# A vector-engine block transpose over the RMS row buffer, placed in the up-projection loop after the token scales

A Trainium2 kernel in raw Bass, reviewed for correctness before it was run.

## The reference

~~~python
import jax, jax.numpy as jnp
from jax import lax
import numpy as np
D_MODEL = 2048
BATCH = 1
SEQ = 512
DEPTH = 1
CHUNK = 64
HEAD_DIM = 64
EPS = 1e-5
A_Q_HEADS = 16
A_KV_HEADS = 4
A_GROUP = A_Q_HEADS // A_KV_HEADS
A_WINDOW = 128
A_PREV_CHUNKS = A_WINDOW // CHUNK - 1
A_WIDTH = A_Q_HEADS * HEAD_DIM
A_KV_WIDTH = A_KV_HEADS * HEAD_DIM
B_HEADS = 16
B_PREV_CHUNKS = 8
B_REL_CLIP = 256
B_WIDTH = B_HEADS * HEAD_DIM
IN_WIDTH = A_WIDTH + 2 * A_KV_WIDTH + 3 * B_WIDTH
D_FF = 4 * D_MODEL
NEG_INF = -1e30
kernel_name = "gated_chunk_hybrid_swa_relbias_encoder"
def rms_norm(x, g):
    xf = x.astype(jnp.float32)
    y = xf * lax.rsqrt(jnp.mean(xf * xf, axis=-1, keepdims=True) + EPS)
    return (y * g.astype(jnp.float32)).astype(x.dtype)
def gather_band(k, n_prev):
    b, s, h, d = k.shape
    nc = s // CHUNK
    kc = k.reshape(b, nc, CHUNK, h, d)
    kp = jnp.pad(kc, ((0, 0), (n_prev, 0), (0, 0), (0, 0), (0, 0)))
    band = jnp.stack([kp[:, j:j + nc] for j in range(n_prev + 1)], axis=2)
    return band.reshape(b, nc, (n_prev + 1) * CHUNK, h, d)
def band_valid(nc, n_prev):
    c = np.arange(nc)[:, None]
    j = np.arange((n_prev + 1) * CHUNK)[None, :]
    return jnp.asarray(c - n_prev + j // CHUNK >= 0)
def band_rel(n_prev):
    i = np.arange(CHUNK)[:, None]
    j = np.arange((n_prev + 1) * CHUNK)[None, :]
    return n_prev * CHUNK + i - j
def chunk_band_attention(q, k, v, n_prev, bias, sinks):
    b, s, hk, g, dh = q.shape
    nc = s // CHUNK
    kw = (n_prev + 1) * CHUNK
    qc = q.reshape(b, nc, CHUNK, hk, g, dh)
    kb = gather_band(k, n_prev)
    vb = gather_band(v, n_prev)
    sc = jnp.einsum('bnqhgd,bnkhd->bnhgqk', qc, kb).astype(jnp.float32) * (dh ** -0.5) + bias
    valid = band_valid(nc, n_prev)[None, :, None, None, None, :]
    sc = jnp.where(valid, sc, NEG_INF)
    if sinks is not None:
        sink = jnp.broadcast_to(sinks.astype(jnp.float32)[None, None, :, :, None, None],
                                sc.shape[:-1] + (1,))
        p = jax.nn.softmax(jnp.concatenate([sc, sink], axis=-1), axis=-1)[..., :kw]
    else:
        p = jax.nn.softmax(sc, axis=-1)
    o = jnp.einsum('bnhgqk,bnkhd->bnqhgd', p.astype(v.dtype), vb)
    return o.reshape(b, s, hk * g * dh)
def alibi_bias():
    slopes = (2.0 ** (-8.0 * np.arange(1, A_Q_HEADS + 1) / A_Q_HEADS)).astype(np.float32)
    dist = np.abs(band_rel(A_PREV_CHUNKS)).astype(np.float32)
    bias = -slopes.reshape(A_KV_HEADS, A_GROUP)[:, :, None, None] * dist[None, None]
    return jnp.asarray(bias)
def rel_pos_bias(table):
    idx = np.clip(band_rel(B_PREV_CHUNKS), -B_REL_CLIP, B_REL_CLIP) + B_REL_CLIP
    return table.astype(jnp.float32)[:, idx][:, None]
def setup_inputs(seed: int = 0) -> dict:
    key = jax.random.key(seed)
    ks = jax.random.split(key, 16)
    f32 = jnp.float32
    def w(k, shape, fan_in):
        return jax.random.normal(k, shape, f32) * (fan_in ** -0.5)
    return {
        "x": jax.random.normal(ks[0], (BATCH, SEQ, D_MODEL), f32),
        "norm_mix_g": 1.0 + 0.05 * jax.random.normal(ks[1], (DEPTH, D_MODEL), f32),
        "w_in": w(ks[2], (DEPTH, D_MODEL, IN_WIDTH), D_MODEL),
        "a_sinks": 0.5 * jax.random.normal(ks[3], (DEPTH, A_KV_HEADS, A_GROUP), f32),
        "b_rel_bias": 0.1 * jax.random.normal(ks[4], (DEPTH, B_HEADS, 2 * B_REL_CLIP + 1), f32),
        "w_branch_a": w(ks[5], (DEPTH, A_WIDTH, D_MODEL), A_WIDTH),
        "w_branch_b": w(ks[6], (DEPTH, B_WIDTH, D_MODEL), B_WIDTH),
        "w_gate": w(ks[7], (DEPTH, D_MODEL, 2 * D_MODEL), D_MODEL),
        "w_out": w(ks[8], (DEPTH, D_MODEL, D_MODEL), D_MODEL),
        "norm_mlp_g": 1.0 + 0.05 * jax.random.normal(ks[9], (DEPTH, D_MODEL), f32),
        "w_mlp_in": w(ks[10], (DEPTH, D_MODEL, D_FF), D_MODEL),
        "w_mlp_out": w(ks[11], (DEPTH, D_FF, D_MODEL), D_FF),
        "norm_final_g": 1.0 + 0.05 * jax.random.normal(ks[12], (D_MODEL,), f32),
    }
def reference(x, norm_mix_g, w_in, a_sinks, b_rel_bias, w_branch_a, w_branch_b, w_gate,
              w_out, norm_mlp_g, w_mlp_in, w_mlp_out, norm_final_g):
    b, s, _ = x.shape
    bias_a = alibi_bias()
    h = x
    for l in range(DEPTH):
        xn = rms_norm(h, norm_mix_g[l])
        proj = xn @ w_in[l]
        o1 = A_WIDTH
        o2 = o1 + A_KV_WIDTH
        o3 = o2 + A_KV_WIDTH
        o4 = o3 + B_WIDTH
        o5 = o4 + B_WIDTH
        q_a = proj[..., :o1].reshape(b, s, A_KV_HEADS, A_GROUP, HEAD_DIM)
        k_a = proj[..., o1:o2].reshape(b, s, A_KV_HEADS, HEAD_DIM)
        v_a = proj[..., o2:o3].reshape(b, s, A_KV_HEADS, HEAD_DIM)
        q_b = proj[..., o3:o4].reshape(b, s, B_HEADS, 1, HEAD_DIM)
        k_b = proj[..., o4:o5].reshape(b, s, B_HEADS, HEAD_DIM)
        v_b = proj[..., o5:].reshape(b, s, B_HEADS, HEAD_DIM)
        att_a = chunk_band_attention(q_a, k_a, v_a, A_PREV_CHUNKS, bias_a, a_sinks[l])
        att_b = chunk_band_attention(q_b, k_b, v_b, B_PREV_CHUNKS,
                                     rel_pos_bias(b_rel_bias[l]), None)
        y_a = att_a @ w_branch_a[l]
        y_b = att_b @ w_branch_b[l]
        gates = jax.nn.sigmoid(xn @ w_gate[l])
        merged = gates[..., :D_MODEL] * y_a + gates[..., D_MODEL:] * y_b
        h = h + merged @ w_out[l]
        hn = rms_norm(h, norm_mlp_g[l])
        u = jnp.square(jax.nn.relu(hn @ w_mlp_in[l]))
        h = h + u @ w_mlp_out[l]
    return rms_norm(h, norm_final_g)
_drawn_inputs = setup_inputs
def setup_inputs(seed=0):
    import zlib
    import numpy as np
    out = dict(_drawn_inputs(seed))
    spreads = {}
    factors = {'norm_mix_g': 4.055, 'a_sinks': 52.776, 'b_rel_bias': 8.0, 'norm_mlp_g': 2.921}
    for name, (base, spread) in spreads.items():
        noise = np.random.default_rng([zlib.crc32(name.encode()), seed]).standard_normal(out[name].shape)
        drawn = base * np.exp(spread * noise) if base else spread * noise
        out[name] = __import__('jax').numpy.asarray(drawn.astype(out[name].dtype))
    for name, factor in factors.items():
        out[name] = (out[name] * factor).astype(out[name].dtype)
    return out
~~~

## The kernel before

This version passed the check below.

Parts that the change does not touch are left out, as marked.

~~~python
from contextlib import ExitStack
import numpy as np
import concourse.bass as bass
from concourse import mybir
F32 = mybir.dt.float32
F32R = mybir.dt.float32r
ALU = mybir.AluOpType
ACT = mybir.ActivationFunctionType
AX = mybir.AxisListType
P = 128
D = 2048
SEQ = 512
CHUNK = 64
DH = 64
A_HEADS, A_KV, B_HEADS = 16, 4, 16
HEADS = A_HEADS + B_HEADS
A_WIDTH, A_KVW, B_WIDTH = A_HEADS * DH, A_KV * DH, B_HEADS * DH
REL = 256
D_FF = 4 * D
EPS = 1e-5
MASKED = -1e30
LOWEST = -3.0e38
KB = D // P
TT = SEQ // P
CB = 256
KU = 4
QC = 512
LAND, SPLIT = 4, 2
KP = KB // 2
FORMS = 7
SUBS = D_FF // CB
UP_UNITS = 4 * SUBS
IN_TURN = ((0, 0), (0, 1), (1, 0), (1, 1), (0, 2), (0, 3), (1, 2), (1, 3))
UP_ORDER = (list(IN_TURN) + [(s, v) for s in range(2, SUBS - 2) for v in range(4)]
            + [(SUBS - 2 + s, v) for s, v in IN_TURN])
UP_END = len(IN_TURN)
UP_FORM = (0, 3, 5, 1, 4, 2, 6)
CHUNKS = SUBS // 4
STEPS = 2 * CHUNKS
PIECES = 2 * FORMS
RING, RAW_SLOTS, FORM_SLOTS = 4, 12, 10
QUARTERS = (0, 2, 1, 3)
X2_AT = ((0, 7), (1, 3), (1, 7), (2, 3))
BLOCK_OF, SUM_OF = {0: 0, 3: 3, 5: 2}, {1: 0, 4: 1, 2: 2, 6: 3}
FORM_ORDER = (6, 1, 4, 0, 2, 3, 5)
FORMS_AT = {7: (6,), 8: (1,), 10: (4,), 11: (0,), 12: (2,), 13: (3, 5)}
ADDED = (None, (1, 1, 0), (0, 1, 1), (0, 0, 0), (1, 1, 1), (0, 1, 0), (1, 0, 0))
STRIP = 512
REL_ROW = 640
BLOCKS = ([("k", "a", 0), ("q", "a", 0), ("v", "a", 0), ("q", "a", 1), ("k", "b", 0), ("q", "a", 2),
# ... lines 51 to 57 left out
SCORES_AT = [13 + 2 * k for k in range(16)] + [46, 48, 51, 53, 56, 59, 62, 65, 68, 71, 74, 76, 78, 81, 83, 85]
TURN_AT = [n + 1 for n in SCORES_AT]
PV_AT = [n + 2 for n in SCORES_AT]
# ... lines 61 to 97 left out
PV_BANK = 7
PROBS = sum(n for _, n, _, _, _ in head_tiles(HEADS - 1))
def build(nc, x, w_in, a_sinks, b_rel_bias, w_branch_a, w_branch_b, w_gate, w_out,
          norm_final_g, x_features, norm_gains, identity_in, alibi_in, up_units, up_ends, down_blocks, out):
    rel_rows = nc.dram_tensor("rel_rows", (B_HEADS, REL_ROW), F32, kind="Internal").ap()
    hidden_rows = nc.dram_tensor("hidden_rows", (CHUNKS, 4, P, 4, CB), F32, kind="Internal").ap()
    up_totals = nc.dram_tensor("up_totals", (2, 4, P, UP_END, CB), F32, kind="Internal").ap()
    down_totals = nc.dram_tensor("down_totals", (CHUNKS, 2, 4, P, 4, QC), F32, kind="Internal").ap()
# ... lines 106 to 112 left out
    with ExitStack() as ctx:
        def sb(name, shape, dt=F32, into=ctx):
            return into.enter_context(nc.sbuf_tensor(name, shape, dt))
        def sem(name):
            return ctx.enter_context(nc.semaphore(name))
        bank = ctx.enter_context(nc.psum_tensor("bank", [P, 8, 512], F32))
# ... lines 119 to 127 left out
        scale = sb("scale", [P, 2, TT])
        rms_row = sb("rms_row", [P, SEQ])
        mixers = ExitStack()
        landing = sb("landing", [P, LAND, 1024], F32, mixers)
# ... lines 132 to 318 left out
        tile_added = sem("tile_added")
        block_raw = sem("block_raw")
        form_summed = sem("form_summed")
        form_hi_done = sem("form_hi_done")
# ... lines 323 to 355 left out
        NBR = D // CB
        SQUARED_X = 4 * 2
        SQUARED_H = 4 * TT
        WARM_UP = 16
        SPREAD_BANK = 6
# ... lines 361 to 527 left out
        def _(act):
# ... lines 529 to 545 left out
            def rms_to_all():
                act.wait_ge(row_made, 1)
                nc.scalar.activation(rms_row[:], bank[:, SPREAD_BANK, :], ACT.Copy).then_inc(row_ready, 1)
            def evacuate(c):
                kind, mixer, i = BLOCKS[c]
# ... lines 551 to 809 left out
        def _(dve):
# ... lines 811 to 843 left out
            def by_token(blocks):
                return rms_row[:].unsqueeze(1).broadcast_to([P, blocks, SEQ])
            def scale_block(c):
                kind, mixer, i = BLOCKS[c]
# ... lines 848 to 866 left out
                else:
                    r = (i % 2) * DH
                    for hh in range(4):
                        src = bank[(hh % 2) * DH:(hh % 2 + 1) * DH, 2 * (c % 2) + hh // 2, :]
                        ins = nc.vector.scalar_tensor_tensor(
                            out=scaled[r:r + DH, hh, :], in0=src, scalar=DH ** -0.5,
                            in1=rms_row[r:r + DH, :], op0=ALU.mult, op1=ALU.mult)
                ins.then_inc(scaled_ready, 1)
            def block_lo(c):
# ... lines 876 to 1005 left out
                    attended(HEADS - 1)
                    scale_block(N_BLOCKS1 - 1)
                dve.wait_ge(at_hi_done, g + 1)
                nc.vector.tensor_tensor(at_lo[:, 2 * g:2 * g + 2, :], feat[:, 2 * g:2 * g + 2, :],
                                        at_hi[:, 2 * g:2 * g + 2, :].bitcast(F32), ALU.subtract)\
                    .then_inc(at_lo_done, 1)
            def scaled_a(b, s, nb):
                dve.wait_ge(unit_used, 4 * b + 2)
                dve.wait_ge(gate_ready, 2 * nb + 2)
                nc.vector.tensor_tensor(feat[:, bass.ds(2 * nb, 2), :], gate[:, s, 0], bank[:, 0:2, :], ALU.mult)\
                    .then_inc(branch_a, 1)
            def merge_b(b, s, nb):
                dve.wait_ge(unit_used, 4 * b + 4)
                nc.vector.tensor_tensor(gate[:, s, 1], gate[:, s, 1], bank[:, 2:4, :], ALU.mult)\
                    .then_inc(branch_b, 1)
                dve.wait_ge(branch_a, nb + 1)
                dve.wait_ge(branch_b, nb + 1)
                nc.vector.tensor_tensor(feat[:, bass.ds(2 * nb, 2), :], feat[:, bass.ds(2 * nb, 2), :],
                                        gate[:, s, 1], ALU.add).then_inc(merged, 1)
            def gate_logits(b, s, m, nb):
                dve.wait_ge(unit_used, 4 * b + 4)
                dve.wait_ge(merged, nb - 1)
                nc.vector.tensor_tensor(gate[:, s, m], bank[:, 2 * m:2 * m + 2, :], by_token(2), ALU.mult)\
                    .then_inc(scaled_ready, 1)
            with dve.Fori(0, LOOP2) as i:
                for j in range(2):
                    b = i * PER2 + (B2 + 3 * j)
                    nb = i * 2 + j
                    if j == 1:
                        split(b, 0)
                        split(b, 1)
                        gate_logits(b - 1, 0, 1, nb + 1)
                    split(b, 2)
                    split(b, 3)
                    scaled_a(b, j, nb)
                    split(b + 1, 0)
                    split(b + 1, 1)
                    merge_b(b, j, nb)
                    split(b + 1, 2)
                    split(b + 1, 3)
                    split(b + 2, 0)
                    split(b + 2, 1)
                    gate_logits(b + 1, j, 0, nb + 2)
                    split(b + 2, 2)
                    split(b + 2, 3)
                split(i * PER2 + (B2 + PER2), 0)
                split(i * PER2 + (B2 + PER2), 1)
                gate_logits(i * PER2 + (B2 + PER2 - 1), 1, 1, i * 2 + 3)
            def merged_part(nb):
                dve.wait_ge(merged_hi, nb + 1)
                nc.vector.tensor_tensor(xn_lo[:, 2 * nb:2 * nb + 2, :], feat[:, 2 * nb:2 * nb + 2, :],
                                        xn_hi[:, 2 * nb:2 * nb + 2, :].bitcast(F32), ALU.subtract)\
                    .then_inc(merged_lo, 1)
            merged_part(0)
            split(B2_END, 2)
            merged_part(1)
            split(B2_END, 3)
            scaled_a(B2_END, 0, NBR - 2)
            merged_part(2)
            for u in range(4):
                split(B2_END + 1, u)
                if u == 1:
                    merge_b(B2_END, 0, NBR - 2)
                if u == 3:
                    scaled_a(B2_END + 1, 1, NBR - 1)
                merged_part(3 + u)
            def residual(i):
                cols = slice(QUARTERS[i] * QC, (QUARTERS[i] + 1) * QC)
                dve.wait_ge(x2_landed[QUARTERS[i]], 16)
                for t in range(TT):
                    if t < TT - 1:
                        dve.wait_ge(tile_done, (TT - 1) * i + t + 1)
                    else:
                        dve.wait_ge(unit_used, 4 * (B3 + 2 * i) + 8)
                    nc.vector.tensor_tensor(x_tok[:, t, cols], x_tok[:, t, cols], bank[:, quad_of(i) + t, :],
                                            ALU.add).then_inc(tile_added, 1)
            def form_block(n):
                i = 4 * QUARTERS[n // 4] + n % 4
                slots = slice(0, 8, 7) if i < KP else slice(3, 7, 3)
                dve.wait_ge(turned, n + 1)
                nc.vector.scalar_tensor_tensor(
                    out=form_raw[i % KP][:, slots, :],
                    in0=bank[:, quad_of(n // 4) + n % 4, :].rearrange("p (h n) -> p h n", h=2),
                    scalar=gains[:, 1, i:i + 1], in1=rms_row[:].rearrange("p (h n) -> p h n", h=2),
                    op0=ALU.mult, op1=ALU.mult).then_inc(block_raw, 1)
            def form_sums(k0, k1, before):
                dve.wait_ge(block_raw, 12 + k1)
                dve.wait_ge(form_summed, 5)
                def form(f):
                    return form_raw_b[:, k0:k1, f, :]
                nc.vector.tensor_tensor(form(1), form(7), form(6), ALU.subtract).then_inc(form_summed, 1)
                nc.vector.scalar_tensor_tensor(out=form(2), in0=form(4), scalar=-1.0, in1=form(6), op0=ALU.mult,
                                               op1=ALU.subtract).then_inc(form_summed, 1)
                dve.wait_ge(form_summed, before + 2)
                nc.vector.tensor_tensor(form(5), form(3), form(2), ALU.add).then_inc(form_summed, 1)
            def form_low(kp):
                dve.wait_ge(form_hi_done, kp + 1)
                nc.vector.tensor_tensor(form_lo[kp], form_raw[kp][:, 0:FORMS, :], form_hi[kp].bitcast(F32),
                                        ALU.subtract).then_inc(form_lo_done, 1)
            for i in range(4):
                for u in range(8):
                    split(B3 + 2 * i + u // 4, u % 4)
                    if i == 0 and u == 1:
                        merge_b(B2_END + 1, 1, NBR - 1)
                        merged_part(NBR - 1)
                    if i > 0 and u == 1:
                        residual(i - 1)
                    if i > 0 and u in (5, 6):
                        for k in (0, 1):
                            form_block(4 * (i - 1) + 2 * (u - 5) + k)
                    if i == 3 and u in (3, 4, 5, 7):
                        form_low((3, 4, 5, 7).index(u))
            def up_sums(n):
                dve.wait_ge(up_landed[n % 3], up_landings(n))
                raw = up_raw[n % 3]
                nc.vector.tensor_tensor(raw[:, 4:6, :], raw[:, 1:4:2, :], raw[:, 0:1, :].broadcast_to([P, 2, CB]), ALU.add)\
                    .then_inc(up_summed, 1)
                before = 3 * (n - UP_END)
                dve.wait_ge(up_summed, before + 1)
                nc.vector.tensor_tensor(raw[:, 6, :], raw[:, 4, :], raw[:, 3, :], ALU.add).then_inc(up_summed, 1)
                dve.wait_ge(up_summed, before + 2)
                nc.vector.tensor_tensor(raw[:, 7, :], raw[:, 6, :], raw[:, 2, :], ALU.add).then_inc(up_summed, 1)
            def up_low(n):
                dve.wait_ge(up_hi_done, n + 1)
                nc.vector.tensor_tensor(up_lo[n % 2], up_raw[n % 3][:, 1:8, :], up_hi[n % 2].bitcast(F32),
                                        ALU.subtract).then_inc(up_lo_done, 1)
            def mixed_products(s):
                done = 5 * s
                dve.wait_ge(up_used, up_place(s, 3) + 1)
                dve.wait_ge(first_copied, s + 1)
                if s:
                    dve.wait_ge(hidden_ready, s)
                q1 = first_term[:, s % 2:s % 2 + 1, :].broadcast_to([P, 2, CB])
                fifth, seventh = up_products(s, 3, 4), up_products(s, 4, 5)
                nc.vector.tensor_tensor(mix[:, 0:5:4, :], up_products(s, 1, 6, 4), q1, ALU.add).then_inc(mixed, 1)
                dve.wait_ge(mixed, done + 1)
                nc.vector.tensor_tensor(mix[:, 5:6, :], fifth, mix[:, 4:5, :], ALU.subtract).then_inc(mixed, 1)
                nc.vector.tensor_tensor(mix[:, 6:7, :], seventh, mix[:, 4:5, :], ALU.add).then_inc(mixed, 1)
                dve.wait_ge(mixed, done + 3)
                nc.vector.tensor_tensor(mix[:, 1:3, :], up_products(s, 2, 7, 4), mix[:, 5:7, :], ALU.add)\
                    .then_inc(mixed, 1)
            def fourth_block(s):
                nc.vector.tensor_tensor(mix[:, 3:4, :], up_products(s, 3, 4), mix[:, 6:7, :], ALU.subtract)\
                    .then_inc(mixed, 1)
            def hidden(s):
                dve.wait_ge(mixed, 5 * s + 5)
                if s:
                    dve.wait_ge(hidden_stored, 16 * s)
                nc.vector.scalar_tensor_tensor(out=hidden_out[:], in0=mix[:, 0:4, :], scalar=0.0, in1=mix[:, 0:4, :],
                                               op0=ALU.max, op1=ALU.mult).then_inc(hidden_ready, 1)
            def token_scales():
                dve.wait_ge(squared, SQUARED_X + SQUARED_H)
                total, v, both, square = (stat[:, k, :] for k in (0, 1, 2, 4))
                first_rms = stat[:, 5, :]
                step(nc.vector.tensor_reduce(total, squares[:], AX.X, ALU.add))
                step(nc.vector.tensor_scalar(v, total, 1.0 / D, EPS, ALU.mult, ALU.add))
                step(nc.vector.tensor_tensor(square, first_rms, first_rms, ALU.mult))
                step(nc.vector.tensor_tensor(both, square, v, ALU.mult))
                step(nc.vector.reciprocal(scale[:, 0, :], both))
                nc.vector.tensor_scalar(scale[:, 1, :], scale[:, 0, :], -1.0, None, ALU.mult).then_inc(scale_ready, 1)
            up_low(0)
            residual(3)
            up_low(1)
            for k in range(12, 16):
                form_block(k)
            def first_block_sum(f):
                k = places[0]
                if f == 1:
                    dve.wait_ge(blocks_landed[2], 16)
                    dve.wait_ge(blocks_landed[3], 16)
                    a, b = token_block[:], raw_form[k[6]]
                elif f == 2:
                    dve.wait_ge(blocks_landed[0], 16)
                    dve.wait_ge(block_summed, 1)
                    a, b = raw_form[k[1]], raw_form[k[0]]
                elif f == 4:
                    a, b = raw_form[k[0]], token_block[:]
                else:
                    dve.wait_ge(blocks_landed[1], 16)
                    dve.wait_ge(block_summed, 2)
                    a, b = raw_form[k[3]], raw_form[k[2]]
                nc.vector.tensor_tensor(raw_form[k[f]], a, b, ALU.add if f == 5 else ALU.subtract).then_inc(block_summed, 1)
            for n in range(2, UP_UNITS):
                if n == UP_UNITS - 1:
                    first_block_sum(1)
                    mixed_products(SUBS - 2)
                up_low(n)
                if n == 2:
                    form_sums(0, 2, 5)
                    form_sums(2, 4, 8)
                if n in (3, 4):
                    for kp in (2 * n - 2, 2 * n - 1):
                        form_low(kp)
                if UP_ORDER[n - 2][1] == 3 and n < UP_UNITS - 1:
                    mixed_products(UP_ORDER[n - 2][0])
                if n > 2 and UP_ORDER[n - 3][1] == 3:
                    fourth_block(UP_ORDER[n - 3][0])
                    hidden(UP_ORDER[n - 3][0])
                if n == 28:
                    token_scales()
                if not summed_in_dram(min(n + 2, UP_UNITS - 1)):
                    up_sums(n + 2)
            def form_split_lo(c, f):
                dve.wait_ge(split_form_hi, form_count(c, f))
                dve.wait_ge(block_summed, 4 * c + (3, 2, 4, 4, 3, 4, 1)[f])
                k = places[c][f]
                nc.vector.tensor_tensor(split_form[k][:, 0], raw_form[k], split_form[k][:, 1].bitcast(F32),
                                        ALU.subtract).then_inc(split_form_lo, 1)
            def piece_low(i):
                dve.wait_ge(piece_hi, i + 1)
                part = ring[i % RING]
                nc.vector.tensor_tensor(part[:, 1, :], raw_of(i), part[:, 0, :].bitcast(F32), ALU.subtract)\
                    .then_inc(piece_lo, 1)
            def add_product(m, j):
                n = m % 2
                dve.wait_ge(piece_used, PIECES * m + 2 * j + 2)
                if m == 0 and j == 1:
                    dve.wait_ge(tile_added, 4 * TT)
                    dve.wait_ge(scale_ready, 1)
                if j in (4, 5):
                    dve.wait_ge(evacuated, PIECES * m + 2 * (j - 3) + 2)
                elif m >= 2:
                    dve.wait_ge(evacuated, PIECES * (m - 1))
                if m >= STEPS - 2 and j == 1:
                    dve.wait_ge(corrected, 6 * (m - STEPS + 3))
                for t in range(2):
                    src = bank[:, down_bank(m, j) + t, :]
                    if j == 0 and m < 2:
                        ins = nc.vector.tensor_copy(first_sum[:, n, t, :], src)
                    elif j == 0:
                        ins = nc.vector.tensor_tensor(first_sum[:, n, t, :], first_sum[:, n, t, :], src, ALU.add)
                    else:
                        row, half, minus = ADDED[j]
                        dst = x_tok[:, 2 * row + t, half * D // 2 + n * QC:half * D // 2 + (n + 1) * QC]
                        ins = nc.vector.scalar_tensor_tensor(
                            out=dst, in0=src, scalar=scale[:, minus, 2 * row + t:2 * row + t + 1], in1=dst,
                            op0=ALU.mult, op1=ALU.add)
                    ins.then_inc(evacuated, 1)
            def add_first_sum(m):
                n = m % 2
                dve.wait_ge(evacuated, PIECES * m + 2)
                for row, half, minus in ((0, 1, 1), (1, 0, 0), (1, 1, 1)):
                    for t in range(2):
                        dst = x_tok[:, 2 * row + t, half * D // 2 + n * QC:half * D // 2 + (n + 1) * QC]
                        nc.vector.scalar_tensor_tensor(
                            out=dst, in0=first_sum[:, n, t, :], scalar=scale[:, minus, 2 * row + t:2 * row + t + 1],
                            in1=dst, op0=ALU.mult, op1=ALU.add).then_inc(corrected, 1)
            def times_gain(q, t0, t1, count):
                dve.wait_ge(squared, SQUARED_X + SQUARED_H + count)
                h = x_tok[:, t0:t1, q * QC:(q + 1) * QC]
                gain = gain_row[:, q * QC:(q + 1) * QC].unsqueeze(1).broadcast_to([P, t1 - t0, QC])
                nc.vector.tensor_tensor(h, h, gain, ALU.mult).then_inc(gained, 1)
            for i in range(PIECES * STEPS):
                m, p = i // PIECES, i % PIECES
                if i == 0:
                    fourth_block(SUBS - 2)
                    first_block_sum(2)
                    first_block_sum(4)
                    form_split_lo(0, 0)
                elif i == 1:
                    hidden(SUBS - 2)
                    form_split_lo(0, 1)
                elif m == 0 and p >= 6 and p % 2 == 0:
                    form_split_lo(0, p // 2)
                piece_low(i)
                if i == 1:
                    mixed_products(SUBS - 1)
                    fourth_block(SUBS - 1)
                elif i == 3:
                    first_block_sum(5)
                    form_split_lo(0, 2)
                elif i == 6:
                    hidden(SUBS - 1)
                if i % 2 == 0 and i >= 4:
                    g = i // 2 - 2
                    add_product(g // FORMS, g % FORMS)
                    if g % FORMS == 0 and g // FORMS >= STEPS - 2:
                        add_first_sum(g // FORMS)
                if m % 2 == 1 and m < STEPS - 1:
                    for f in FORMS_AT.get(p, ()):
                        form_split_lo(m // 2 + 1, f)
                if m == STEPS - 1 and p == 7:
                    dve.wait_ge(gain3_landed, 16)
                    times_gain(0, 0, TT, 4)
                if m == STEPS - 1 and p == 9:
                    times_gain(2, 0, TT, 8)
            def final_scale(t, done, last):
                c = stat[:, 5, t:t + 1]
                whole, end = x_tok[:, t, done * QC:(done + 1) * QC], x_tok[:, t, last * QC:(last + 1) * QC]
                nc.vector.tensor_scalar(whole, whole, c, None, ALU.mult)
                nc.vector.scalar_tensor_tensor(out=end, in0=end, scalar=c, in1=gain_row[:, last * QC:(last + 1) * QC],
                                               op0=ALU.mult, op1=ALU.mult).then_inc(dve_scaled, 1)
            times_gain(1, 0, 2, 10)
            add_product(STEPS - 1, 5)
            times_gain(3, 2, 4, 12)
            inverse_rms(0, 2, SQUARED_X + SQUARED_H + 14, 2)
            dve.wait_ge(gained, 2)
            final_scale(0, 2, 3)
            add_product(STEPS - 1, 6)
            final_scale(1, 2, 3)
            inverse_rms(2, 4, SQUARED_X + SQUARED_H + 16, 3)
            dve.wait_ge(evacuated, PIECES * STEPS)
            final_scale(2, 0, 1)
            final_scale(3, 0, 1)
        @block.gpsimd
        def _(pool):
            def add(out, a, b):
                return nc.gpsimd.tensor_tensor(out, a, b, ALU.add)
            def subtract(out, a, b):
                return nc.gpsimd.tensor_tensor(out, a, b, ALU.subtract)
            def form_sums():
                pool.wait_ge(block_raw, 8)
                def form(f):
                    return form_raw_a[:, :, f, :]
                subtract(form(1), form(7), form(6)).then_inc(form_summed, 1)
                subtract(form(4), form(0), form(7)).then_inc(form_summed, 1)
                pool.wait_ge(form_summed, 1)
                subtract(form(2), form(1), form(0)).then_inc(form_summed, 1)
                pool.wait_ge(form_summed, 3)
                add(form(5), form(3), form(2)).then_inc(form_summed, 1)
                pool.wait_ge(block_raw, 12)
                subtract(form_raw_b[:, :, 4, :], form_raw_b[:, :, 0, :], form_raw_b[:, :, 7, :]).then_inc(form_summed, 1)
            def totals(m, part):
                if m < 2:
                    blocks, sums = up_ends[m], up_totals[m]
                else:
                    step = m - 2
                    blocks, sums = down_blocks[step // 2, step % 2], down_totals[step // 2, step % 2]
                def copied(src, dst):
                    pool.dma_start(dst, src).then_inc(totals_copied, 16)
                def added(src, dst):
                    pool.dma_start(dst, src, accum_op=ALU.add, max_dma_last_dim=8192).then_inc(totals_added, 16)
                if part == 0:
                    copied(blocks[0], sums[0])
                    copied(blocks[1], sums[1])
                elif part == 1:
                    pool.wait_ge(totals_copied, 16 * (4 * m + 2))
                    added(blocks[1], sums[0])
                    added(blocks[2], sums[1])
                elif part == 2:
                    pool.wait_ge(totals_added, 16 * (4 * m + 2))
                    copied(sums[0], sums[2])
                elif part == 3:
                    pool.wait_ge(totals_copied, 16 * (4 * m + 3))
                    added(blocks[2], sums[2])
                elif part == 4:
                    pool.wait_ge(totals_added, 16 * (4 * m + 3))
                    copied(sums[2], sums[3])
                else:
                    pool.wait_ge(totals_copied, 16 * (4 * m + 4))
                    added(blocks[3], sums[3])
            for m in range(2 + STEPS):
                pool.wait_ge(unit_used, 12 + 8 * m if m < 10 else 84 + 10 * (m - 9))
                for part in range(6):
                    totals(m, part)
            form_sums()
            def block_sum(c, f):
                k = places[c]
                if f == 1:
                    pool.wait_ge(blocks_landed[2], 16 * c + 16)
                    pool.wait_ge(blocks_landed[3], 16 * c + 16)
                    ins = subtract(raw_form[k[1]], token_block[:], raw_form[k[6]])
                elif f == 2:
                    pool.wait_ge(blocks_landed[0], 16 * c + 16)
                    pool.wait_ge(block_summed, 4 * c + 1)
                    ins = subtract(raw_form[k[2]], raw_form[k[1]], raw_form[k[0]])
                elif f == 4:
                    ins = subtract(raw_form[k[4]], raw_form[k[0]], token_block[:])
                else:
                    pool.wait_ge(blocks_landed[1], 16 * c + 16)
                    pool.wait_ge(block_summed, 4 * c + 2)
                    ins = add(raw_form[k[5]], raw_form[k[3]], raw_form[k[2]])
                ins.then_inc(block_summed, 1)
            def next_sum(m, f, products):
                if m % 2 == 1 and m < STEPS - 1:
                    pool.wait_ge(piece_used, PIECES * m + 2 * products)
                    block_sum(m // 2 + 1, f)
            for m in range(STEPS):
                for products, f in enumerate((1, 2, 4, 5)):
                    next_sum(m, f, products + 1)
        @block.tensor
        def _(pe):
            def product(dst, a_hi, a_lo, b_hi, b_lo, start, stop, **kw):
                nc.tensor.matmul(dst, a_hi, b_hi, start=start, stop=False, **kw)
                nc.tensor.matmul(dst, a_hi, b_lo, start=False, stop=False, **kw)
                return nc.tensor.matmul(dst, a_lo, b_hi, start=False, stop=stop, **kw)
            def turn(i, k):
                for t in range(TT):
                    ins = nc.tensor.transpose(bank[:, quad_of(i) + k, t * P:(t + 1) * P],
                                              x_tok[:, t, QUARTERS[i] * QC + k * P:QUARTERS[i] * QC + (k + 1) * P],
                                              identity[:])
                ins.then_inc(turned, 1)
            def spread_rms():
                pe.wait_ge(ones_ready, 1)
                pe.wait_ge(diagonal_ready, 1)
                nc.tensor.matmul(bank[:, SPREAD_BANK, :], ones, rms_diagonal.rearrange("p t n -> p (t n)"),
                                 start=True, stop=True).then_inc(row_made, 1)
            def first_block():
                for u in range(KU):
                    if u == 0:
                        pe.wait_ge(start_lo, 1)
# ... lines 1407 to 1543 left out
            def quarter(i):
                for u in range(8):
# ... lines 1546 to 1549 left out
                    for k in range(2):
                        kb = 2 * u + k
                        for t in range(TT):
                            if kb == 0 and t == 0 and i < 2:
                                pe.wait_ge(att_ready if i == 0 else branch_b, HEADS if i == 0 else NBR)
                            elif kb == 0 and i >= 2:
                                pe.wait_ge(block_raw, 4 * (i - 2) + t + 1)
                            cols = slice(t * P, (t + 1) * P)
                            ins = product(bank[:, quad_of(i) + t, :], xn_hi[:, kb, cols], xn_lo[:, kb, cols],
# ... lines 1559 to 1570 left out
            def up(n, s, v):
                pe.wait_ge(up_lo_done, n + 1)
                if v == 0 and s < 2:
                    pe.wait_ge(block_raw, 12 + 4 * s)
                elif v == 0:
                    pe.wait_ge(mixed, 5 * (s - 1))
# ... lines 1577 to 1625 left out
_INS = ["x", "w_in", "a_sinks", "b_rel_bias", "w_branch_a", "w_branch_b", "w_gate",
# ... lines 1627 to 1635 left out
def kernel(**inputs):
# ... lines 1637 to 1652 left out
    for name in [*_INS, *others]:
        a = np.ascontiguousarray(others[name] if name in others else inputs[name])
        arrays[f"in_{name}"] = a
        args.append(nc.dram_tensor(f"in_{name}", a.shape, _mybir.dt.from_np(a.dtype), kind="ExternalInput").ap())
    args.append(nc.dram_tensor("out_0", (1, SEQ, D), F32, kind="ExternalOutput").ap())
# ... lines 1658 to 1661 left out
~~~

## The change

At unit 28 of the up-projection, once the token scales are made, the vector engine runs one 32x32 block transpose from the first half of `rms_row` into its second half. By then the row has served its last purpose, scaling the sixteen feature blocks, so the buffer is free to use as source and destination. A wait on `block_raw` for all sixteen blocks comes first, so the write cannot overtake a read of the row. The rest of the schedule is unchanged.

~~~diff
--- before.py
+++ after.py
@@ -1202,8 +1202,10 @@
                     fourth_block(UP_ORDER[n - 3][0])
                     hidden(UP_ORDER[n - 3][0])
                 if n == 28:
                     token_scales()
+                    dve.wait_ge(block_raw, 16)
+                    nc.vector.transpose(rms_row[:, 256:512], rms_row[:, 0:256])
                 if not summed_in_dram(min(n + 2, UP_UNITS - 1)):
                     up_sums(n + 2)
             def form_split_lo(c, f):
                 dve.wait_ge(split_form_hi, form_count(c, f))
~~~

## The check

The check is the build for the chip, then a run in the instruction-level simulator with its race detector on. The run must end, and the outputs must be finite and agree with the reference within bounds. The ways it can end:

A. it passes
B. a data race: two accesses to the same memory (SBUF, PSUM or DRAM) that nothing orders, a PSUM bank conflict among them
C. a semaphore race: a wait that different increments can meet, or an increment or clear that is not ordered with a wait and can change what the wait sees
D. deadlock or hang: instructions wait on each other for ever, whether the build finds the cycle, the simulator stops, or the run times out
E. NaN or inf turns up in an output or on the way
F. wrong values: finite, but they differ from the reference by more than the check allows
G. a read of memory that was never written or still holds another tile's data, or an access out of bounds
H. the build refuses the kernel: no space, an operand or instruction that the hardware rules do not allow, or a check of the builder such as low-precision accumulation
I. the chip stops the program with an error

## The review, before the run

The change adds one wait and one instruction to the vector stream, in a fully unrolled Python loop. `UP_UNITS` is 4 * 32 = 128, so `n == 28` occurs exactly once.

**Is `rms_row` dead when it is overwritten?** This is the main risk, because columns 256:512 are destroyed.
- The only writer shown is ScalarE's `nc.scalar.activation(rms_row[:], bank[:, SPREAD_BANK, :], ACT.Copy)`, long before.
- The readers shown are all on the vector engine: `scale_block`, `by_token(2)` in `gate_logits`, and `form_block`.
- The last `form_block` calls are `for k in range(12, 16)`, ahead of the loop over `n`.
- `token_scales` takes the first norm from `stat[:, 5, :]`, not from the row. The final norm uses `stat`, `gain_row` and `x_tok`.
- The row comes from `sb("rms_row", [P, SEQ])` in the outer `ctx`, not in `mixers`, so later allocations do not take its space. Apart from `by_token`, no named view of it appears in the code shown.

**Ordering of the write after the reads.** `form_block` ends in `.then_inc(block_raw, 1)`. It runs for n = 0..11 inside the quarters (four each at i = 1, 2, 3) and for 12..15 afterwards, sixteen in all. `dve.wait_ge(block_raw, 16)` therefore means that every one has completed.

The earlier readers are older in the same queue. `scale_block` and `gate_logits` increment `scaled_ready`, and their results pass through ScalarE before the vector engine uses them again. The code already lets one increment stand for older vector instructions: only the last of four in `scale_block` increments, and so does only the second in `final_scale`.

**Can the wait hang?** No. All sixteen increments belong to instructions issued earlier in this stream. The same stream has already passed this value: at n = 2, `form_sums(2, 4, 8)` waits `block_raw` for 12 + 4 = 16.

**Semaphore counts.** The transpose carries no increment, so no other count moves. `block_raw` has one incrementer shown and no clear, and 16 is its final value.

**Overlap within the instruction.** It reads columns 0:256 and writes 256:512 of the same 128 partitions. The halves are disjoint. Input and output start at partition 0, there is one tensor input, and PSUM is not touched. The vector engine's two-input quadrant hang does not apply.

**Reads of unwritten bytes.** The ScalarE copy wrote the whole [128, 512] row, and the blocks have already been computed from it. The source is initialised and finite.

**Shape and dtype.** The Trainium skill's DMA page, under alternative transpose paths, gives the vector transpose as SBUF to SBUF in 32x32 blocks with both dimensions divisible by 32. Here 128 = 4 * 32 and 256 = 8 * 32, and source and destination have equal shape and dtype. The VectorE page times it on a 128x128 bf16 tile, so several blocks per instruction are normal. Neither page shows an fp32 case, so a builder refusal on dtype cannot be closed by a quoted rule. A 4-byte element fits the 32-bit lanes, which makes refusal unlikely.

**Values.** Block order inside the transpose is irrelevant, since nothing reads the result. Outputs depend on `x_tok`, `scale`, `stat` and `gain_row`, all untouched.

**Timing.** One extra vector instruction delays `up_sums(30)` and what follows. Every consumer waits on semaphores, so only time changes.

The place that deserves the least trust is the operand rule of `nc.vector.transpose` for fp32 at [128, 256], followed by a possible use of `rms_row` in the parts left out.

Chances: A 88%, B 3%, C 1%, D 1%, E 0.5%, F 1.5%, G 0.5%, H 4%, I 0.5%.

Forecast: A

## The result

The version passed the check.

## An earlier try

An earlier version of this change failed with a data race:

~~~text
RaceCondition: Single-core race (core 0)
WRITE(hidden_out) without proper synchronization with prior op READ(hidden_out) that updates hidden_stored to 96, but this WRITE only waited on hidden_stored >= 80. The prior op is SDMA packets on HWDGE queue of SP (qSPDynamicHW) engines 0,1,2,3,4,5,6,7,8,9,10,11,12,13,14,15 (#294 on engine 0).
Prior Instruction I-671 :  SP DMACopy wait:S[hidden_ready]>=6 out=[dt.float32@hidden_rows_set+524544:[[1024, 128], [131072, 4], [1, 256]]] in=[dt.float32@hidden_out_set:[[1024, 128], [256, 4], [1, 256]]] queue=qSPDynamicHW mode=Copy oob_is_err=True cce_op=AluOpType.bypass single_packet=False ant_dge_precooked=True  update:S[hidden_stored]+=16
Current Instruction I-6216 : DVE StreamTranspose out=[dt.float32@hidden_out_set:[[1024, 128], [1, 512]]] in=[dt.float32@up_hi0_set:[[1792, 128], [1, 512]]] 
~~~

From that version to this one:

~~~diff
--- before.py
+++ after.py
@@ -1197,19 +1197,20 @@
                     for kp in (2 * n - 2, 2 * n - 1):
                         form_low(kp)
                 if UP_ORDER[n - 2][1] == 3 and n < UP_UNITS - 1:
                     mixed_products(UP_ORDER[n - 2][0])
                 if n > 2 and UP_ORDER[n - 3][1] == 3:
                     fourth_block(UP_ORDER[n - 3][0])
                     hidden(UP_ORDER[n - 3][0])
                 if n == 28:
                     token_scales()
-                    nc.vector.transpose(hidden_out[:, 0:2, :].rearrange('p b n -> p (b n)'), up_hi0[:, 0:2, :].bitcast(F32).rearrange('p b n -> p (b n)'))
+                    dve.wait_ge(block_raw, 16)
+                    nc.vector.transpose(rms_row[:, 256:512], rms_row[:, 0:256])
                 if not summed_in_dram(min(n + 2, UP_UNITS - 1)):
                     up_sums(n + 2)
             def form_split_lo(c, f):
                 dve.wait_ge(split_form_hi, form_count(c, f))
                 dve.wait_ge(block_summed, 4 * c + (3, 2, 4, 4, 3, 4, 1)[f])
                 k = places[c][f]
                 nc.vector.tensor_tensor(split_form[k][:, 0], raw_form[k], split_form[k][:, 1].bitcast(F32),
                                         ALU.subtract).then_inc(split_form_lo, 1)
             def piece_low(i):
~~~

## Why

The new instruction writes half of a buffer that other work used earlier. Safety needs at least that every earlier access has finished, that nothing needs the old contents later, and that the instruction itself is legal.

**The earlier try decides the first point.** That version also ran a block transpose at `n == 28`, with `hidden_out` as destination and no wait of its own. `hidden(s)` runs when `UP_ORDER[n - 3][1] == 3`. Those entries sit at indices 5, 7, 11, 15, 19 and 23 of `UP_ORDER`, so `hidden(0)` to `hidden(5)` run at n = 8, 10, 14, 18, 22 and 26.

The sixth call waits with `dve.wait_ge(hidden_stored, 16 * s)`, which is 80. It raises `hidden_ready` to 6. The SP DMA waiting for `S[hidden_ready]>=6` then reads `hidden_out` and brings `hidden_stored` to 96. The next vector wait for 96 is in `hidden(6)`, at n = 30. The transpose at 28 had therefore "only waited on hidden_stored >= 80", as the detector said: a write over a buffer that a DMA could still be reading.

**Why `rms_row` differs.** Its readers in the printed code are vector instructions: `scale_block`, `gate_logits` through `by_token(2)`, and `form_block`. No DMA reads it there. The last readers are the sixteen `form_block` calls, each ending in `.then_inc(block_raw, 1)`. The quarters at i = 1, 2 and 3 issue four each, and `for k in range(12, 16)` issues the rest before the loop over `n`. `dve.wait_ge(block_raw, 16)` stands after all of them and covers the last increment. Older readers precede them in the same in-order queue.

**The added wait is not the only cover.** At n = 2, `form_sums(2, 4, 8)` reaches `dve.wait_ge(block_raw, 12 + k1)` with k1 = 4. The vector stream has thus already observed 16. By that count the move to a buffer with no reader in flight removes the race, and the new wait restates an order already held. The transpose without the wait was not run.

**No hang.** All sixteen increments come before the wait in the same stream, and none depends on anything after it.

**Values.** `token_scales` squares `stat[:, 5, :]`, and the final scaling uses `stat` and `gain_row`. No printed line reads `rms_row` after the transpose, so its contents do not reach the output. The run agreed with the reference.

**Legality.** Source columns 0:256 and destination columns 256:512 are disjoint, and both dimensions are multiples of 32. The earlier try already carried a `StreamTranspose` of fp32 over [128, 512] past the build and into the race detector, so the build accepts fp32; the pass of this version covers its own 256 columns.

**Small slips, not run.** The transpose placed before the last four `form_block` calls, without its wait, would have them read the transposed half, tokens 256 to 511, with no semaphore after its write: a race report or finite wrong values. With its wait it would hang there, since those four calls supply the missing increments later in the same stream. On the increments printed, a wait for 17 would also hang.

**Not settled.** The two versions differ in destination, source and wait together, so no run isolates one of them. Lines left out might touch `rms_row`; the pass says only that any such access was ordered and did no harm to the output.

## On a chip

The build and the simulator accepted an fp32 vector block transpose, but the VectorE skill page times that path only for bf16, so its result and cost in fp32 on a chip rest on no measurement shown. No printed line reads the transposed half, so its values would not change the output.

## The review in hindsight

The forecast was right. The deciding step was to list the readers of `rms_row`, count sixteen `block_raw` increments in the vector stream, and see that `form_sums(2, 4, 8)` had already waited for 16. That closed the race and the hang together.

The largest doubt, an fp32 refusal by the builder, did not come true; the earlier try shows the same instruction type in fp32 reaching the race detector.

One statement goes further than the printed lines: that the results of `scale_block` and `gate_logits` "pass through ScalarE before the vector engine uses them again". The argument did not need it, since the vector queue is in order and the later `form_block` increments cover those reads.

## What to carry to other kernels

When an instruction is given a buffer as scratch, list that buffer's readers and writers on every engine and DMA queue and any later need of its old contents, then compare, for each earlier access, the last completion count with the highest value the writing engine has waited for. In the earlier try that comparison was 96 against 80 for `hidden_out`, a race; here it is 16 against 16 for `rms_row`. A wait made on the engine's previous use of a buffer does not cover the DMA which that use started.
